# A change to a kernel

A Trainium2 kernel in raw Bass. Each change is traced through the code before it is run; then its result is given, and at the end why.

## The inputs

From the reference program:

~~~python
D_MODEL = 2048
BATCH = 1
SEQ = 512
DEPTH = 1
CHUNK = 64
Q_BLOCK = 128
HEAD_DIM = 128
N_HEADS_DIFF = D_MODEL // 256
DIFF_QK_DIM = HEAD_DIM // 2
N_HEADS_FOX = D_MODEL // 256
WIDTH_DIFF = N_HEADS_DIFF * HEAD_DIM
WIDTH_FOX = N_HEADS_FOX * HEAD_DIM
D_IN_PROJ = 3 * WIDTH_DIFF + 3 * WIDTH_FOX + N_HEADS_FOX
D_FF = 4 * D_MODEL
EPS = 1e-6
OFF_QA = WIDTH_DIFF
OFF_KA = 2 * WIDTH_DIFF
OFF_VA = 3 * WIDTH_DIFF
OFF_QB = 3 * WIDTH_DIFF + WIDTH_FOX
OFF_KB = 3 * WIDTH_DIFF + 2 * WIDTH_FOX
OFF_VB = 3 * WIDTH_DIFF + 3 * WIDTH_FOX
kernel_name = "hybrid_diff_fox_gated_block"
_drawn_inputs = setup_inputs
def setup_inputs(seed: int = 0) -> dict:
    key = jax.random.key(seed)
    ks = jax.random.split(key, 24)
    f32 = jnp.float32
    def dense(k, fan_in, fan_out):
        return jax.random.normal(k, (DEPTH, fan_in, fan_out), f32) * fan_in ** -0.5
    def gain(k, n):
        return 1.0 + 0.05 * jax.random.normal(k, (DEPTH, n), f32)
    def small(k, n, scale=0.01):
        return scale * jax.random.normal(k, (DEPTH, n), f32)
    return {
        "x": jax.random.normal(ks[0], (BATCH, SEQ, D_MODEL), f32),
        "norm_mix": gain(ks[1], D_MODEL),
        "w_in": dense(ks[2], D_MODEL, D_IN_PROJ),
        "b_forget": 2.0 + 0.5 * jax.random.normal(ks[3], (DEPTH, N_HEADS_FOX), f32),
        "qnorm_diff": gain(ks[4], DIFF_QK_DIM),
        "knorm_diff": gain(ks[5], DIFF_QK_DIM),
        "lambda_q1": small(ks[6], DIFF_QK_DIM, 0.1),
        "lambda_k1": small(ks[7], DIFF_QK_DIM, 0.1),
        "lambda_q2": small(ks[8], DIFF_QK_DIM, 0.1),
        "lambda_k2": small(ks[9], DIFF_QK_DIM, 0.1),
        "subln_diff": gain(ks[10], HEAD_DIM),
        "qnorm_fox": gain(ks[11], HEAD_DIM),
        "knorm_fox": gain(ks[12], HEAD_DIM),
        "w_branch_diff": dense(ks[13], WIDTH_DIFF, D_MODEL),
        "w_branch_fox": dense(ks[14], WIDTH_FOX, D_MODEL),
        "w_gate": dense(ks[15], D_MODEL, 2 * D_MODEL),
        "b_gate": small(ks[16], 2 * D_MODEL),
        "w_out": dense(ks[17], D_MODEL, D_MODEL),
        "norm_mlp": gain(ks[18], D_MODEL),
        "w_mlp_up": dense(ks[19], D_MODEL, D_FF),
        "w_mlp_down": dense(ks[20], D_FF, D_MODEL),
    }
def setup_inputs(seed=0):
    import zlib
    import numpy as np
    out = dict(_drawn_inputs(seed))
    spreads = {}
    factors = {'qnorm_diff': 3.07,
     'lambda_q1': 132.872,
     'lambda_k2': 166.166,
     'qnorm_fox': 6.37,
     'knorm_fox': 7.322,
     'b_gate': 24.169,
     'lambda_k1': 4.879}
    for name, (base, spread) in spreads.items():
        noise = np.random.default_rng([zlib.crc32(name.encode()), seed]).standard_normal(out[name].shape)
        drawn = base * np.exp(spread * noise) if base else spread * noise
        out[name] = __import__('jax').numpy.asarray(drawn.astype(out[name].dtype))
    for name, factor in factors.items():
        out[name] = (out[name] * factor).astype(out[name].dtype)
    return out
~~~

## The kernel

This version passes the check below. Parts that the changes do not touch are left out, as marked.

~~~python
import math
from contextlib import ExitStack
import concourse.bass as bass
from concourse import mybir
F32 = mybir.dt.float32
F32R = mybir.dt.float32r
I32 = mybir.dt.int32
ACT = mybir.ActivationFunctionType
ALU = mybir.AluOpType
P = 128
KU = 4
SPLITS = 4
RAWS = 4
LEAD = 3
EPS = 1e-6
RSQRT_MAGIC = 0x5F3759DF
RSQRT_STEPS = 12
SOFTMAX_STEPS = (14, 15, 17, 19)
TURN_STEPS = ((16, 17, 20, 22), (16, 17, 19, 21))
PV_STEPS = (23, 22)
NORM_STEPS = ((5, 8, 26), (6, 9))
NORM_LENGTHS = ((3, 4, 4), (4, 4))
NORM_INVERTS = ((1, 1, 2), (2, 2))
NORM_SIDES = ((0, 1, 0), (1, 0))
BIAS_STEP = 12
WARM = 10
X_GROUPS = ((0, 1), (1, 2), (2, 4), (4, 8), (8, 12), (12, 16))
VALUE_COLS = ((2048, 512), (2560, 512), (5120, 344), (5464, 344), (5808, 344))
MASKED = 1e30
LAMBDA_INIT = 0.8 - 0.6 * math.exp(-0.3 * 0)
def at_least(eng, sem, value):
    if not (isinstance(value, int) and value <= 0):
        eng.wait_ge(sem, value)
class Work:
    def __init__(self, unit, job, loop=0, units_per_turn=0, jobs_per_turn=0):
        assert units_per_turn % (2 * RAWS) == 0 and jobs_per_turn % 2 == 0
        self.unit, self.job = unit, job
        self.loop, self.upt, self.jpt = loop, units_per_turn, jobs_per_turn
    def then(self, units, jobs=1):
        return Work(self.unit + units, self.job + jobs, self.loop, self.upt, self.jpt)
    def units_done(self, n):
        return self.unit + n + self.loop * self.upt if self.upt else self.unit + n
    def loads(self, n):
        half = (self.unit + n) // 2
        v = 16 * (half // RAWS + 1)
        return v + self.loop * (16 * self.upt // 2 // RAWS) if self.upt else v
    def bank(self):
        return self.job % 2
def tile(tensor, m):
    return tensor[:, m] if isinstance(m, int) else tensor[:, bass.ds(m, 1)].rearrange("p a s -> p (a s)")
def norm_no(kind, which, i):
    first, final = isinstance(i, int) and i == 0, isinstance(i, int) and i == 7
# ... lines 53 to 57 left out
def build(nc, x, w_in, b_forget, w_branch_diff, w_branch_fox, w_gate, w_out, w_mlp_up, w_mlp_down,
          x_tiles, columns, out):
    _, S, D = x.shape
    assert x.shape[0] == 1 and w_in.shape[0] == 1 and S == 512
    DT = D // P
    TB = S // P
    HD = P
    WD, WF = w_branch_diff.shape[1], w_branch_fox.shape[1]
    H = WD // P
    NF = b_forget.shape[1]
    FF = w_mlp_up.shape[2]
    CH = FF // D
    JU = DT // KU
    BU = H // KU
    assert HD == P and WF == WD and NF == H == 8 and DT == 16 and CH * D == FF
    HALF = DT // 2
    PAIRS = FF // (2 * P)
    COLS = D // (2 * P)
    WINDOWS = PAIRS // COLS
    GROUPS = COLS * WINDOWS
    CLOSING = GROUPS - COLS
    EVENTS = GROUPS + COLS - 1
    BLOCKS = D // S
    VALUES = Work(0, 0)
    VU = len(VALUE_COLS) * DT
    HEADS = VALUES.then(VU, 0)
    HU, HJ = 4 * JU, 4
    QK_COLS = (0, WD, 3 * WD, 3 * WD + WF)
    TAIL = HEADS.then(H * HU, H * HJ)
    TAIL_GATES = (DT - 2, 2 * DT - 2, DT - 1, 2 * DT - 1)
    MERGE = TAIL.then(HU, HJ)
    MU, MJ = 2 * BU, 2
    PROJ = MERGE.then(DT * MU, DT * MJ)
    GATE_PAIRS = DT - 2
    GATE_UNITS = 4 * GATE_PAIRS
    PU = BLOCKS * DT
    ALL_UNITS = PROJ.unit + PU
    UPS = GATE_UNITS + PAIRS * 4
    outt = out[0].rearrange("(b p) d -> p b d", p=P)
    u_rows = nc.dram_tensor("u_rows", (PAIRS, P, 7 * 2 * P), F32, kind="Internal").ap()
    sum_rows = nc.dram_tensor("sum_rows", (COLS, P, 4 * 2 * P), F32, kind="Internal").ap()
    v_rows = nc.dram_tensor("v_rows", (S, WD + WF), F32, kind="Internal").ap()
    g_rows = nc.dram_tensor("g_rows", (2 * D, S), F32, kind="Internal").ap()
    with ExitStack() as ctx:
        def sb(name, shape, dt=F32):
            return ctx.enter_context(nc.sbuf_tensor(name, shape, dt))
        def sem(name):
            return ctx.enter_context(nc.semaphore(name))
        ident = sb("ident", [P, P])
# ... lines 107 to 124 left out
        r2 = sb("r2", [P, TB])
        def over(stack, name, shape, dt=F32):
            return stack.enter_context(nc.sbuf_tensor(name, shape, dt))
# ... lines 128 to 163 left out
        pair_hi = [t[:, 0:2 * 7 * P].rearrange("p (k i c) -> p k i c", k=2, i=7) for t in (hi_0, hi_1)]
        pair_lo = [t[:, 0:2 * 7 * P].rearrange("p (k i c) -> p k i c", k=2, i=7) for t in (lo_0, lo_1)]
# ... lines 166 to 179 left out
        def down_slice(e, a, l):
            return slots[e % 8][l][:, 2 * P * a:2 * P * (a + 1)]
        last_acts = [t[:, :].rearrange("p (i s) -> p i s", i=4) for t in (pad_46, pad_57)]
        def acts_of(s):
            return last_acts if s == 7 else (acts[:, 0:4], acts[:, 4:8])
# ... lines 185 to 212 left out
        jobs = [ctx.enter_context(nc.psum_tensor(f"job{i}", [P, S], F32)) for i in range(2)]
        scores = [ctx.enter_context(nc.psum_tensor(f"scores{i}", [P, S], F32)) for i in range(2)]
        turned = ctx.enter_context(nc.psum_tensor("turned", [P, S], F32))
        wide = ctx.enter_context(nc.psum_tensor("wide", [P, S], F32))
        stats = ctx.enter_context(nc.psum_tensor("stats", [P, S], F32))
        heads_out = ctx.enter_context(nc.psum_tensor("heads_out", [P, S], F32))
        bank_sets = [[scores[0], scores[1], turned, wide], [jobs[0], jobs[1], stats, heads_out]]
# ... lines 220 to 248 left out
        x2_loaded = [sem(f"x2_loaded{i}") for i in range(TB)]
        x2_stored = [sem(f"x2_stored{i}") for i in range(TB)]
# ... lines 251 to 256 left out
        (sums_first, sums_second, sums_ready, pair_hi_ready, pair_lo_ready, pair_used, c_first, c_second,
         c_third, c_fourth, c_ready, u_rectified, u_squared, p1_copied) = map(
            sem, ("sums_first sums_second sums_ready pair_hi_ready pair_lo_ready pair_used c_first c_second "
                  "c_third c_fourth c_ready u_rectified u_squared p1_copied").split())
        u_first, u_second, u_summed = sem("u_first"), sem("u_second"), sem("u_summed")
        slice_loaded = [sem(f"slice_loaded{i}") for i in range(8)]
        (slice_hi, slice_ready, part_stored, sum_loaded, total_ready, out_turned, out_scaled, out_added) = map(
            sem, ("slice_hi slice_ready part_stored sum_loaded total_ready out_turned out_scaled out_added").split())
        def down_unit(g, j):
            return UPS + 4 * g + j
        def crosses_end(g, j):
            return (g + 2 * j) % PAIRS == PAIRS - 1
        def down_loads(g, j):
            n = down_unit(g, j)
            return n * 8 + (32 - 8 * j) + 32 * sum(crosses_end(i, j) for i in range(g + 1))
        def out_loads(n):
            return 16 * (n // (2 * RAWS) + 1) if n >= 0 else 0
        def raw_flat(n, w):
            return raw[:, n // 2 % RAWS, KU * (n % 2):KU * (n % 2 + 1)].rearrange("p c s -> p (c s)")[:, 0:w]
        def in_early(work, n):
            return not work.upt and HEADS.unit <= work.unit + n < HEADS.unit + SPLITS
        def flat(split, n, w):
            return split[:, n % SPLITS].rearrange("p c s -> p (c s)")[:, 0:w]
        def head_hooks(step, u, i, work):
# ... lines 281 to 290 left out
        def _(sp):
            def load_half(work, half, source):
                slot = (work.unit // 2 + half) % RAWS
                at_least(sp, split_ready, work.units_done(2 * half) - 2 * RAWS + 2)
                sp.dma_start(raw[:, slot], source).then_inc(raw_loaded[slot], 16)
# ... lines 296 to 307 left out
            def load_x(group):
                k, end = X_GROUPS[group]
                sp.dma_start(main[:, k:end], x_tiles[k:end].rearrange("k p s -> p k s")).then_inc(x_loaded[group], 16)
# ... lines 311 to 333 left out
            def gate_pair_loads(i, odd):
                for j in range(4):
                    sp.wait_ge(pair_lo_ready, i * 8 + (odd * 4 + j - 3))
                    load_gates(i, odd, j)
# ... lines 338 to 348 left out
            def load_v(i, kind):
                at_least(sp, pv_ready, i * 2 + (kind - 1))
                sp.dma_start(v_tok[kind].rearrange("p (b d) -> p b d", b=TB),
                             vt[:, :, bass.ds(i * P + kind * WD, P)]).then_inc(v_loaded[kind], 16)
# ... lines 353 to 364 left out
            def head_loads(i):
                turn_loads(i, Work(HEADS.unit, HEADS.job, i, HU, HJ), w_in, lambda j: i * P + QK_COLS[j])
# ... lines 367 to 373 left out
            def merge_loads(work, m):
                load_job(work, w_branch_diff, m * P, halves=1)
                load_job(work.then(BU, 1), w_branch_fox, m * P, halves=1)
# ... lines 377 to 439 left out
            with sp.Fori(1, PAIRS) as p:
                for j in range(4):
                    sp.wait_ge(pair_lo_ready, p * 4 + (GATE_UNITS + j - 3))
                    load_pair(p, j)
            wd = w_mlp_down[0].rearrange("(s h p) c -> h p s c", h=2, p=P)
            def load_down(g, j):
                sp.wait_ge(pair_lo_ready, down_unit(g, j) - 3)
                at, cols_of = (g + 2 * j) % PAIRS, slice(2 * P * (g % COLS), 2 * P * (g % COLS + 1))
                for h in range(2):
                    into = pairs[j][:, :, 2 * h:2 * h + 2].rearrange("p k i c -> p k (i c)")
                    if crosses_end(g, j):
                        sp.dma_start(into[:, 0], wd[h, :, at, cols_of]).then_inc(pair_loaded[j], 16)
                        sp.dma_start(into[:, 1], wd[h, :, 0, cols_of]).then_inc(pair_loaded[j], 16)
                    else:
                        sp.dma_start(into, wd[h, :, at:at + 2, cols_of]).then_inc(pair_loaded[j], 16)
            def load_slice(e):
                sp.wait_ge(pair_used, UPS - 3 + e // 2 if e < 8 else down_unit(e - 8, 0) + 1)
                sp.wait_ge(u_stored, 16 * (e % PAIRS + 1))
                sp.dma_start(slots[e % 8][1].bitcast(F32), u_rows[e % PAIRS]).then_inc(slice_loaded[e % 8], 16)
            for g in range(GROUPS):
                for j in range(4):
                    load_down(g, j)
                    if g == 0 and j > 1:
                        load_slice(2 * j - 4)
                        load_slice(2 * j - 3)
                    if g == 1 and j == 0:
                        for e in range(4, 8):
                            load_slice(e)
                    if g > 0 and j == 1 and g + 7 < EVENTS:
                        load_slice(g + 7)
        @block.gpsimd
        def _(pool):
            pool.memset(ident[:, :], 0.0).then_inc(consts_ready, 1)
            pool.memset(ones[:, :], 1.0).then_inc(consts_ready, 1)
            pool.memset(causal[:, :], 0.0).then_inc(consts_ready, 1)
            pool.memset(halves[:, :], 1.0).then_inc(consts_ready, 1)
            pool.memset(one_half[:, :], 0.5).then_inc(consts_ready, 1)
# ... lines 477 to 486 left out
            pool.iota(spare[:, :], [[-1, S]], base=S - P, channel_multiplier=1,
                      allow_small_or_imprecise_dtypes=True).then_inc(dist_ready, 1)
            pool.wait_ge(dist_ready, 1)
            pool.tensor_scalar(side[:, 3], spare[:, :], 0.0, 1.0, ALU.max, ALU.mult).then_inc(dist_ready, 1)
# ... lines 491 to 510 left out
            def store_part(g):
                pool.wait_ge(c_ready, GATE_PAIRS + PAIRS + g + 1)
                into = sum_rows[g % COLS].rearrange("p (a s) -> p a s", a=4)
                if g < COLS:
                    pool.dma_start(into, blocks[:, 0:4]).then_inc(part_stored, 16)
                else:
                    pool.wait_ge(part_stored, 16 * g)
                    pool.dma_start(into, blocks[:, 0:4], accum_op=ALU.add).then_inc(part_stored, 16)
            def load_sum(g):
                at_least(pool, out_turned, g - CLOSING)
                pool.dma_start(sum_in[:, :, :], sum_rows[g % COLS].rearrange("p (a s) -> p a s", a=4)
                               ).then_inc(sum_loaded, 16)
            def add_out(g):
                pool.wait_ge(out_scaled, g - CLOSING + 1)
                q = g % COLS
                pool.dma_start(outt[:, :, 2 * P * q:2 * P * (q + 1)], out_tok[:, :, :], accum_op=ALU.add
                               ).then_inc(out_added, 16)
            for g in range(CLOSING):
                store_part(g)
            pool.wait_ge(part_stored, 16 * CLOSING)
            pool.wait_ge(u_stored, 16 * PAIRS)
            for b in range(TB):
                pool.wait_ge(x2_stored[b], 16 * BLOCKS)
            load_sum(CLOSING)
            for g in range(CLOSING, GROUPS):
                if g + 1 < GROUPS:
                    load_sum(g + 1)
                add_out(g)
            pool.wait_ge(out_added, 16 * COLS)
        @block.scalar
        def _(act):
            def round_unit(work, n):
                u = work.unit + n
                if not work.upt and u >= ALL_UNITS:
                    return
                slot, part = u // 2 % RAWS, KU * (u % 2)
                act.wait_ge(raw_loaded[slot], work.loads(n) + out_loads(u - PROJ.unit))
                if in_early(work, n):
                    act.wait_ge(pair_used, GATE_UNITS - 1)
                elif u - SPLITS in range(HEADS.unit, HEADS.unit + SPLITS) and not work.upt:
                    act.wait_ge(pair_used, GATE_UNITS)
                else:
                    at_least(act, unit_used, work.units_done(n + 1) - SPLITS)
                into = early_hi[u - HEADS.unit] if in_early(work, n) else w_hi[:, u % SPLITS]
                nc.scalar.activation(into, raw[:, slot, part:part + KU], ACT.Copy).then_inc(hi_ready, 1)
            def take_for_norm(kind, which, i, source, gain):
                n = norm_no(kind, which, i)
# ... lines 558 to 610 left out
            def load_x(group):
                k, end = X_GROUPS[group]
                act.dma_start(main[:, k:end], x_tiles[k:end].rearrange("k p s -> p k s")).then_inc(x_loaded[group], 16)
# ... lines 614 to 623 left out
            def gain_x(k):
                act.wait_ge(h_ready, k + 1)
                nc.scalar.activation(main[:, k], main[:, k], ACT.Copy, scale=cols[:, k:k + 1]).then_inc(gained, 1)
# ... lines 627 to 684 left out
            def round_pair(n, j, ready, pairs=pairs, pair_hi=pair_hi):
                act.wait_ge(sums_ready, n + 1)
                at_least(act, pair_used, ready)
                nc.scalar.activation(pair_hi[j % 2], pairs[j][:, :, 1:8], ACT.Copy).then_inc(pair_hi_ready, 1)
            def copy_p1(p, b, blocks):
                act.wait_ge(pair_used, p * 4 + 4)
                nc.scalar.activation(blocks[:, 2], bank_sets[b][3][:, 0:2 * P], ACT.Copy).then_inc(p1_copied, 1)
# ... lines 692 to 768 left out
            def round_merged(m, slot):
                act.wait_ge(merged_ready, m + 1)
                nc.scalar.activation(tile(a_hi, m), merged[slot], ACT.Copy).then_inc(m_hi, 1)
# ... lines 772 to 835 left out
            GU, GP = GATE_UNITS, GATE_PAIRS
# ... lines 837 to 845 left out
            def finish_pair(p):
                act.wait_ge(c_ready, p + (GP + 1))
                if isinstance(p, int) and p == 0:
                    for t in range(TB):
                        act.wait_ge(x2_stored[t], 16 * BLOCKS)
                    act.wait_ge(x2_turned, 4 * BLOCKS)
                else:
                    act.wait_ge(u_stored, p * 16)
                tiles = blocks[:, 0:4].rearrange("p (t i) s -> p i t s", i=2)
                nc.scalar.activation(u_blocks[:, 2:4], tiles[:, 0], ACT.Relu).then_inc(u_rectified, 1)
                nc.scalar.activation(u_blocks[:, 0:2], tiles[:, 1], ACT.Relu, scale=-1.0).then_inc(u_rectified, 1)
                act.wait_ge(u_rectified, p * 2 + 2)
                nc.scalar.activation(u_blocks[:, 0:4], u_blocks[:, 0:4], ACT.Square).then_inc(u_squared, 1)
            def store_u(p):
                act.wait_ge(u_summed, p + 1)
                into = u_rows[p] if isinstance(p, int) else u_rows[bass.ds(p, 1)].rearrange("a p c -> p (a c)")
                act.dma_start(into, u_blocks[:, 1:8].rearrange("p a s -> p (a s)")).then_inc(u_stored, 16)
            def up_pairs(i, first=False):
                for m in range(8):
                    n = i * 8 + (GU + m)
                    if not (first and m < 4):
                        round_pair(n, m % 4, n - 1)
                    if m == 1 and not first:
                        copy_p1(i * 2 + (GP - 1), 1, blocks)
                    if m == 5:
                        copy_p1(i * 2 + GP, 0, blocks)
                    if m == 0 and not first:
                        store_u(i * 2 - 2)
                    if m == 2 and not first:
                        finish_pair(i * 2 - 1)
                    if m == 4 and not first:
                        store_u(i * 2 - 1)
                    if m == 6:
                        finish_pair(i * 2)
            up_pairs(0, first=True)
            with act.Fori(1, PAIRS // 2) as i:
                up_pairs(i)
            def round_slice(e):
                act.wait_ge(slice_loaded[e % 8], 16 * (e // 8 + 1))
                hi, lo = slots[e % 8]
                nc.scalar.activation(hi, lo.bitcast(F32), ACT.Copy).then_inc(slice_hi, 1)
            def scale_out(g):
                act.wait_ge(out_turned, g - CLOSING + 1)
                at_least(act, out_added, 16 * (g - CLOSING))
                for b in range(TB):
                    last = nc.scalar.activation(out_tok[:, b], bank_sets[g % 2][b // 2][:, 2 * P * (b % 2):2 * P * (b % 2 + 1)],
                                                ACT.Copy, scale=r2[:, b:b + 1])
                last.then_inc(out_scaled, 1)
            round_slice(0)
            round_slice(1)
            for g in range(GROUPS):
                for j in range(4):
                    n = down_unit(g, j)
                    round_pair(n, j, n - 1)
                    if j == 0:
                        if g < 2:
                            store_u(PAIRS - 2 + g)
                        if g == CLOSING + 2:
                            act.wait_ge(r2_ready, 1)
                            act.wait_ge(u_stored, 16 * PAIRS)
                        if g >= CLOSING + 2:
                            scale_out(g - 2)
                    if j == 1:
                        if 2 <= g < CLOSING + 2:
                            act.wait_ge(part_stored, 16 * (g - 1))
                        at_least(act, total_ready, g - 1 - CLOSING)
                        copy_p1(GP + PAIRS + g - 1, (g - 1) % 2, blocks)
                    if g == 0 and j == 0:
                        round_slice(2)
                        round_slice(3)
                    if g == 0 and j == 1:
                        round_slice(4)
                        round_slice(5)
                    if g == 0 and j == 2:
                        finish_pair(PAIRS - 1)
                        round_slice(6)
                        round_slice(7)
                    if j == 3 and g + 8 < EVENTS:
                        round_slice(g + 8)
            act.wait_ge(total_ready, GROUPS - 1 - CLOSING)
            copy_p1(GP + PAIRS + GROUPS - 1, (GROUPS - 1) % 2, blocks)
            scale_out(GROUPS - 2)
            scale_out(GROUPS - 1)
        @block.vector
        def _(dve):
            def split_unit(work, n):
                u = work.unit + n
                if not work.upt and u >= ALL_UNITS:
                    return
                slot, part = u // 2 % RAWS, KU * (u % 2)
                dve.wait_ge(hi_ready, work.units_done(n + 1))
                hi, lo = w_hi[:, u % SPLITS], w_lo[:, u % SPLITS]
                if in_early(work, n):
                    hi, lo = early_hi[u - HEADS.unit], early_lo[u - HEADS.unit]
                nc.vector.tensor_tensor(lo, raw[:, slot, part:part + KU], hi.bitcast(F32),
                                        ALU.subtract).then_inc(split_ready, 1)
            def rsqrt(v, ready, count):
                bits = v[:, 5].bitcast(I32)
                steps = 0
                def step(instruction, wait=True):
                    nonlocal steps
                    steps += 1
                    instruction.then_inc(ready, 1)
                    if wait:
                        dve.wait_ge(ready, count + steps)
                step(nc.vector.tensor_scalar(v[:, 1], v[:, 0], -0.5, None, ALU.mult), wait=False)
                step(nc.vector.tensor_scalar(bits, v[:, 0].bitcast(I32), 1, None, ALU.logical_shift_right))
                step(nc.vector.tensor_scalar(bits, bits, -1, RSQRT_MAGIC, ALU.mult, ALU.add))
# ... lines 954 to 1056 left out
            def norm_step(kind, i, t, work):
                for which in range(3 - kind):
                    if t == NORM_STEPS[kind][which] + NORM_INVERTS[kind][which]:
                        invert_rms(kind, which, i)
# ... lines 1061 to 1137 left out
            def sum_pairs(n, j):
                t = pair_sets[j // 2]
                for i in range(2):
                    if isinstance(n, int) and n >= UPS:
                        dve.wait_ge(pair_loaded[j + i], down_loads((n - UPS) // 4, j + i))
                    else:
                        dve.wait_ge(pair_loaded[j + i], n * 8 + (32 - 8 * j))
                nc.vector.tensor_tensor(t[:, :, 4:6], t[:, :, 1:3], t[:, :, 0:1].broadcast_to([P, 4, 2, P]),
                                        ALU.add).then_inc(sums_first, 2)
                dve.wait_ge(sums_first, n + 2)
                nc.vector.tensor_tensor(t[:, :, 6], t[:, :, 4], t[:, :, 2], ALU.add).then_inc(sums_second, 2)
                dve.wait_ge(sums_second, n + 2)
                nc.vector.tensor_tensor(t[:, :, 7], t[:, :, 6], t[:, :, 3], ALU.add).then_inc(sums_ready, 2)
            def split_pair(n, j, pairs=pairs, pair_hi=pair_hi, pair_lo=pair_lo):
                dve.wait_ge(pair_hi_ready, n + 1)
                nc.vector.tensor_tensor(pair_lo[j % 2], pairs[j][:, :, 1:8], pair_hi[j % 2].bitcast(F32),
                                        ALU.subtract).then_inc(pair_lo_ready, 1)
            def halves_of(bank):
                return bank[:, :].rearrange("p (i s) -> p i s", i=2)
            def combine_early(p, b, blocks):
                p2_p6, p4_p5, p7_p3 = map(halves_of, bank_sets[b][0:3])
                dve.wait_ge(p1_copied, p + 1)
                nc.vector.tensor_tensor(blocks[:, 0:2], p2_p6, blocks[:, 2:3].broadcast_to([P, 2, 2 * P]),
                                        ALU.add).then_inc(c_first, 1)
                dve.wait_ge(c_first, p + 1)
                nc.vector.tensor_tensor(blocks[:, 4], blocks[:, 1], p7_p3[:, 0], ALU.add).then_inc(c_second, 1)
                nc.vector.tensor_tensor(blocks[:, 5], blocks[:, 1], p4_p5[:, 1], ALU.add).then_inc(c_third, 1)
                dve.wait_ge(c_second, p + 1)
                nc.vector.tensor_tensor(blocks[:, 2:4], p4_p5, blocks[:, 4:5].broadcast_to([P, 2, 2 * P]),
                                        ALU.add).then_inc(c_fourth, 1)
            def combine_late(p, b, blocks):
                p7_p3 = halves_of(bank_sets[b][2])
                dve.wait_ge(c_third, p + 1)
                nc.vector.tensor_tensor(blocks[:, 1], blocks[:, 5], p7_p3[:, 1], ALU.add).then_inc(c_ready, 1)
# ... lines 1172 to 1306 left out
            def combine_acts(s):
                plain, sums = acts_of(s)
                dve.wait_ge(acts_filled, s + 1)
                nc.vector.tensor_tensor(sums[:, 0:2], plain[:, 1:3], plain[:, 0:1].broadcast_to([P, 2, 2 * P]),
                                        ALU.subtract).then_inc(acts_first, 1)
                dve.wait_ge(acts_first, s + 1)
                nc.vector.scalar_tensor_tensor(sums[:, 2], sums[:, 1], -1.0, plain[:, 1], ALU.mult,
                                               ALU.subtract).then_inc(acts_second, 1)
                dve.wait_ge(acts_second, s + 1)
                nc.vector.scalar_tensor_tensor(sums[:, 3], sums[:, 2], -1.0, plain[:, 3], ALU.mult,
                                               ALU.subtract).then_inc(acts_ready, 1)
            def split_acts(s):
                plain, sums = acts_of(s)
                dve.wait_ge(h2_hi, s + 1)
                if s < 7:
                    nc.vector.tensor_tensor(h_slices[s][:, :, 1], acts[:, 1:8], h_slices[s][:, :, 0].bitcast(F32),
                                            ALU.subtract).then_inc(h2_ready, 1)
                else:
                    nc.vector.tensor_tensor(h_slices[s][:, 0:3, 1], plain[:, 1:4],
                                            h_slices[s][:, 0:3, 0].bitcast(F32), ALU.subtract)
                    nc.vector.tensor_tensor(h_slices[s][:, 3:7, 1], sums, h_slices[s][:, 3:7, 0].bitcast(F32),
                                            ALU.subtract).then_inc(h2_ready, 1)
            for q in range(BLOCKS):
                for u in range(DT):
# ... lines 1331 to 1346 left out
            GU, GP = GATE_UNITS, GATE_PAIRS
# ... lines 1348 to 1350 left out
            sum_pairs(GU + 2, 2)
            combine_acts(6)
            split_pair(GU + 2, 2)
            combine_acts(7)
            split_acts(6)
            split_pair(GU + 3, 3)
            split_acts(7)
            sum_pairs(GU + 4, 0)
            def sum_u(p):
                u = u_blocks
                dve.wait_ge(u_squared, p + 1)
                nc.vector.tensor_tensor(u[:, 4:6], u[:, 1:3], u[:, 0:1].broadcast_to([P, 2, 2 * P]),
                                        ALU.subtract).then_inc(u_first, 1)
                dve.wait_ge(u_first, p + 1)
                nc.vector.scalar_tensor_tensor(u[:, 6], u[:, 5], -1.0, u[:, 1], ALU.mult,
                                               ALU.subtract).then_inc(u_second, 1)
                dve.wait_ge(u_second, p + 1)
                nc.vector.scalar_tensor_tensor(u[:, 7], u[:, 6], -1.0, u[:, 3], ALU.mult,
                                               ALU.subtract).then_inc(u_summed, 1)
            def up_pairs(i, first=False):
                for m in range(8):
                    n = i * 8 + (GU + m)
                    if first and m < 4:
                        continue
                    split_pair(n, m % 4)
                    if m == 1:
                        combine_early(i * 2 + (GP - 1), 1, blocks)
                        combine_late(i * 2 + (GP - 1), 1, blocks)
                    if m == 5:
                        combine_early(i * 2 + GP, 0, blocks)
                        combine_late(i * 2 + GP, 0, blocks)
                    if m % 2 == 0:
                        sum_pairs(n + 2, (m + 2) % 4)
                    if m == 3:
                        sum_u(i * 2 - 1)
                    if m == 7:
                        sum_u(i * 2)
            up_pairs(0, first=True)
            dve.wait_ge(x2_squared, TB * BLOCKS)
            nc.vector.tensor_reduce(x2_ms[:, 0], x2_sums[:, :, :], mybir.AxisListType.X, ALU.add).then_inc(r2_step, 1)
            dve.wait_ge(r2_step, 1)
            nc.vector.tensor_scalar(x2_ms[:, 1], x2_ms[:, 0], 1.0 / D, EPS, ALU.mult, ALU.add).then_inc(r2_step, 1)
            dve.wait_ge(r2_step, 2)
            nc.vector.reciprocal(r2[:, :], x2_ms[:, 1]).then_inc(r2_ready, 1)
            with dve.Fori(1, PAIRS // 2) as i:
                up_pairs(i)
            def split_slice(e):
                dve.wait_ge(slice_hi, e + 1)
                hi, lo = slots[e % 8]
                nc.vector.tensor_tensor(lo, lo.bitcast(F32), hi.bitcast(F32), ALU.subtract).then_inc(slice_ready, 1)
            def total(g):
                dve.wait_ge(sum_loaded, 16 * (g - CLOSING + 1))
                dve.wait_ge(c_fourth, GP + PAIRS + g + 1)
                dve.wait_ge(c_ready, GP + PAIRS + g + 1)
                nc.vector.tensor_tensor(sum_in[:, 0:4:2], blocks[:, 0:4:2], sum_in[:, 0:4:2], ALU.add)
                nc.vector.scalar_tensor_tensor(sum_in[:, 1:4:2], blocks[:, 1:4:2], -1.0, sum_in[:, 1:4:2], ALU.mult,
                                               ALU.subtract).then_inc(total_ready, 1)
            split_slice(0)
            split_slice(1)
            for g in range(GROUPS):
                p = GP + PAIRS + g - 1
                for j in range(4):
                    n = down_unit(g, j)
                    split_pair(n, j)
                    if g == 0 and j == 1:
                        split_slice(4)
                    if j == 1:
                        combine_early(p, (g - 1) % 2, blocks)
                        combine_late(p, (g - 1) % 2, blocks)
                        if g > CLOSING:
                            total(g - 1)
                    if g == 0 and j == 2:
                        split_slice(5)
                    if j % 2 == 0 and n + 2 < down_unit(GROUPS, 0):
                        sum_pairs(n + 2, (j + 2) % 4)
                    if g == 0 and j == 0:
                        split_slice(2)
                        split_slice(3)
                    if g == 0 and j == 3:
                        split_slice(6)
                        split_slice(7)
                        sum_u(PAIRS - 1)
                    if j == 3 and g + 8 < EVENTS:
                        split_slice(g + 8)
            combine_early(GP + PAIRS + GROUPS - 1, (GROUPS - 1) % 2, blocks)
            combine_late(GP + PAIRS + GROUPS - 1, (GROUPS - 1) % 2, blocks)
            total(GROUPS - 1)
        @block.tensor
        def _(pe):
            def job(work, act_hi, act_lo, first_tile=0, units=JU, before_unit=None):
                result = jobs[work.bank()]
                for n in range(units):
                    if before_unit is not None:
                        before_unit(n)
                    pe.wait_ge(split_ready, work.units_done(n + 1))
                    slot = (work.unit + n) % SPLITS
                    high, low = w_hi[:, slot], w_lo[:, slot]
                    if in_early(work, n):
                        high, low = early_hi[n], early_lo[n]
                    for k in range(KU):
                        f = first_tile + n * KU + k
                        nc.tensor.matmul(result[:, :], high[:, k], act_hi[:, f], start=(n == 0 and k == 0),
                                         stop=False)
                        nc.tensor.matmul(result[:, :], high[:, k], act_lo[:, f], start=False, stop=False)
                        done = nc.tensor.matmul(result[:, :], low[:, k], act_hi[:, f], start=False,
                                                stop=(n == units - 1 and k == KU - 1))
                    done.then_inc(unit_used, 1)
            def turn_squares(n, squared):
                at_least(pe, eps_ready, n)
# ... lines 1460 to 1705 left out
            def up_slice(s, a, l):
                return h_slices[s][:, a, l]
            def up_unit(n, j, b, slices_wait=False, at=0, slice_of=up_slice):
                pe.wait_ge(pair_lo_ready, n + 1)
                for k in range(2):
                    s = at + 2 * j + k
                    if slices_wait:
                        pe.wait_ge(h2_ready, s + 1)
                    for a, w, bank, half in products:
                        into = bank_sets[b][bank][:, 2 * P * half:2 * P * (half + 1)]
                        high, low = pair_hi[j % 2][:, k, w], pair_lo[j % 2][:, k, w]
                        first = j == 0 and k == 0 and half == 0
                        nc.tensor.matmul(into, high, slice_of(s, a, 0), start=first, stop=False,
                                         skip_group_check=True)
                        nc.tensor.matmul(into, high, slice_of(s, a, 1), start=False, stop=False,
                                         skip_group_check=True)
                        done = nc.tensor.matmul(into, low, slice_of(s, a, 0), start=False,
                                                stop=(j == 3 and k == 1), skip_group_check=True)
                done.then_inc(pair_used, 1)
            def up_pairs(i, first=False):
                for m in range(8):
                    if m == 0:
                        pe.wait_ge(acts_filled, 6) if first else pe.wait_ge(c_ready, i * 2 + (GATE_PAIRS - 1))
                    if m == 4:
                        pe.wait_ge(acts_filled, 8) if first else pe.wait_ge(c_ready, i * 2 + GATE_PAIRS)
                    up_unit(i * 8 + (GATE_UNITS + m), m % 4, m // 4, slices_wait=first and m < 4)
                    if first and m == 0:
                        turn_x2(3)
            up_pairs(0, first=True)
            with pe.Fori(1, PAIRS // 2) as i:
                up_pairs(i)
            def turn_out(g):
                pe.wait_ge(total_ready, g - CLOSING + 1)
                for b in range(TB):
                    for i in range(2):
                        at = 2 * P * (b % 2) + P * i
                        last = nc.tensor.transpose(bank_sets[g % 2][b // 2][:, at:at + P],
                                                   sum_in[:, 2 * (b // 2) + 1 - i, P * (b % 2):P * (b % 2 + 1)],
                                                   ident[:, :])
                last.then_inc(out_turned, 1)
            for g in range(GROUPS):
                pe.wait_ge(c_ready, GATE_PAIRS + PAIRS + g - 1)
                at_least(pe, out_scaled, g - 1 - CLOSING)
                for j in range(4):
                    if g > CLOSING and j == 3:
                        turn_out(g - 1)
                    pe.wait_ge(slice_ready, g + 2 * j + 2)
                    up_unit(down_unit(g, j), j, g % 2, at=g, slice_of=down_slice)
            turn_out(GROUPS - 1)
INPUTS = ["x", "w_in", "b_forget", "w_branch_diff", "w_branch_fox", "w_gate", "w_out", "w_mlp_up", "w_mlp_down"]
def kernel(**inputs):
    import numpy as np
    import concourse.bacc as bacc
    from concourse.bass_utils import run_bass_kernel_spmd
    nc = bacc.Bacc("TRN2", target_bir_lowering=False, num_devices=1)
    arrays, args = {}, []
    rows = {name: np.asarray(inputs[name])[0] for name in (
        "norm_mix", "norm_mlp", "b_gate", "subln_diff", "qnorm_fox", "knorm_fox", "qnorm_diff", "knorm_diff",
        "lambda_q1", "lambda_q2", "lambda_k1", "lambda_k2")}
    columns = [rows[name].reshape(-1, P) for name in ("norm_mix", "norm_mlp", "b_gate", "subln_diff", "qnorm_fox",
                                                      "knorm_fox")]
    columns += [np.concatenate([rows[first], rows[second]]).reshape(1, P) for first, second in (
        ("qnorm_diff", "qnorm_diff"), ("knorm_diff", "knorm_diff"), ("lambda_q1", "lambda_q2"),
        ("lambda_k1", "lambda_k2"))]
    laid_out = {name: np.asarray(inputs[name]) for name in INPUTS}
    laid_out["x_tiles"] = laid_out["x"][0].T.reshape(-1, P, laid_out["x"].shape[1])
    laid_out["columns"] = np.concatenate(columns).T
    for name, value in laid_out.items():
        a = np.ascontiguousarray(value)
        arrays[f"in_{name}"] = a
        args.append(nc.dram_tensor(f"in_{name}", a.shape, mybir.dt.from_np(a.dtype), kind="ExternalInput").ap())
    shape = arrays["in_x"].shape
    args.append(nc.dram_tensor("out", shape, F32, kind="ExternalOutput").ap())
    build(nc, *args)
    result = run_bass_kernel_spmd(nc, [arrays], core_ids=[0])
    return result.results[0]["out"]
~~~

## The check

Each version is built for the chip and then run in the instruction-level simulator with its race detector on. The run must end, and the outputs must be finite and agree with the reference within bounds. A version can fail by a data race, a semaphore race, a deadlock, NaN or inf, wrong values, a read of memory that it has not written, or a refusal by the build. The simulator fills memory that was never written with NaN and refuses most reads of bytes that still belong to an earlier tile. The race detector takes semaphore waits and drains, with what follows from them, as order. Queue order serves between TensorE's matmuls and transposes, except in the row-tile case below; on another engine it does not order a compute instruction's write after an earlier compute instruction's read, whatever the distance. It also counts as data races, when nothing orders them, two engines on one PSUM bank and 32-partition quadrant, reads included; two matmuls from different row tiles of one tiling mode into one bank and quadrant; and two Pool instructions in which different Q7 cores both read or both write the same 16 partitions, the cores being counted from each operand's start partition. A wait on an engine's compute instruction covers its earlier compute instructions. Most reads of SBUF or PSUM bytes last written under another tensor's name are refused, padding included.

## Change 1, to the kernel above

~~~diff
--- before.py
+++ after.py
@@ -260,8 +260,14 @@
                   "c_third c_fourth c_ready u_rectified u_squared p1_copied").split())
         u_first, u_second, u_summed = sem("u_first"), sem("u_second"), sem("u_summed")
         slice_loaded = [sem(f"slice_loaded{i}") for i in range(8)]
-        (slice_hi, slice_ready, part_stored, sum_loaded, total_ready, out_turned, out_scaled, out_added) = map(
-            sem, ("slice_hi slice_ready part_stored sum_loaded total_ready out_turned out_scaled out_added").split())
+        (slice_hi, slice_ready, part_stored, sum_loaded, total_ready, out_turned, out_scaled, out_added,
+         last_done) = map(
+            sem, ("slice_hi slice_ready part_stored sum_loaded total_ready out_turned out_scaled out_added "
+                  "last_done").split())
+        x2_last = pad_46[:, :].rearrange("p (b c) -> p b c", b=TB)
+        LAST, LAST_COLS = GROUPS - 1, slice(D - 2 * P, D)
+        last_bank = [t[:, 0:2 * P] for t in (bank_sets[1 - LAST % 2][2], bank_sets[1 - LAST % 2][3],
+                                             bank_sets[LAST % 2][0], bank_sets[LAST % 2][3])]
         def down_unit(g, j):
             return UPS + 4 * g + j
         def crosses_end(g, j):
@@ -459,14 +465,21 @@
             for g in range(GROUPS):
                 for j in range(4):
                     load_down(g, j)
-                    if g == 0 and j > 1:
-                        load_slice(2 * j - 4)
-                        load_slice(2 * j - 3)
+                    if g == 0 and j > 0:
+                        load_slice(2 * j - 2)
+                        load_slice(2 * j - 1)
                     if g == 1 and j == 0:
-                        for e in range(4, 8):
-                            load_slice(e)
+                        load_slice(6)
+                        load_slice(7)
                     if g > 0 and j == 1 and g + 7 < EVENTS:
                         load_slice(g + 7)
+                    if g == COLS and j == 3:
+                        for b in range(TB):
+                            sp.wait_ge(x2_stored[b], 16 * BLOCKS)
+                        sp.dma_start(x2_last, outt[:, :, LAST_COLS]).then_inc(x2_loaded[0], 16)
+            for b in range(0, TB, 2):
+                sp.wait_ge(x2_added, 4 * BLOCKS + b + 1)
+                sp.dma_start(outt[:, b, LAST_COLS], x2_last[:, b]).then_inc(x2_stored[b], 16)
         @block.gpsimd
         def _(pool):
             pool.memset(ident[:, :], 0.0).then_inc(consts_ready, 1)
@@ -535,8 +548,8 @@
             for g in range(CLOSING, GROUPS):
                 if g + 1 < GROUPS:
                     load_sum(g + 1)
-                add_out(g)
-            pool.wait_ge(out_added, 16 * COLS)
+                    add_out(g)
+            pool.wait_ge(out_added, 16 * (COLS - 1))
         @block.scalar
         def _(act):
             def round_unit(work, n):
@@ -897,35 +910,39 @@
                 for j in range(4):
                     n = down_unit(g, j)
                     round_pair(n, j, n - 1)
+                    if g == 0 and j < 3:
+                        round_slice(2 * j + 2)
+                        round_slice(2 * j + 3)
+                    if g == 0 and j == 3:
+                        copy_p1(GP + PAIRS - 1, 1, blocks)
                     if j == 0:
-                        if g < 2:
-                            store_u(PAIRS - 2 + g)
+                        if 1 <= g <= 2:
+                            store_u(PAIRS - 3 + g)
                         if g == CLOSING + 2:
                             act.wait_ge(r2_ready, 1)
                             act.wait_ge(u_stored, 16 * PAIRS)
                         if g >= CLOSING + 2:
                             scale_out(g - 2)
-                    if j == 1:
+                    if g == 1 and j == 1:
+                        finish_pair(PAIRS - 1)
+                    if g > 0 and j == 1:
                         if 2 <= g < CLOSING + 2:
                             act.wait_ge(part_stored, 16 * (g - 1))
                         at_least(act, total_ready, g - 1 - CLOSING)
                         copy_p1(GP + PAIRS + g - 1, (g - 1) % 2, blocks)
-                    if g == 0 and j == 0:
-                        round_slice(2)
-                        round_slice(3)
-                    if g == 0 and j == 1:
-                        round_slice(4)
-                        round_slice(5)
-                    if g == 0 and j == 2:
-                        finish_pair(PAIRS - 1)
-                        round_slice(6)
-                        round_slice(7)
-                    if j == 3 and g + 8 < EVENTS:
-                        round_slice(g + 8)
-            act.wait_ge(total_ready, GROUPS - 1 - CLOSING)
-            copy_p1(GP + PAIRS + GROUPS - 1, (GROUPS - 1) % 2, blocks)
-            scale_out(GROUPS - 2)
-            scale_out(GROUPS - 1)
+                    if (g > 0 and j == 2 if g < 2 else j == 3) and g + 7 + (g > 1) < EVENTS:
+                        round_slice(g + 7 + (g > 1))
+                    if g == 1 and j == 3:
+                        round_slice(9)
+            act.wait_ge(total_ready, LAST - CLOSING)
+            act.wait_ge(last_done, 1)
+            nc.scalar.activation(blocks[:, 2], bank_sets[LAST % 2][3][:, 0:2 * P], ACT.Copy).then_inc(p1_copied, 1)
+            scale_out(LAST - 1)
+            for b in range(1, TB, 2):
+                act.wait_ge(x2_added, 4 * BLOCKS + b + 1)
+                act.dma_start(outt[:, b, LAST_COLS], x2_last[:, b]).then_inc(x2_stored[b], 16)
+            for b in range(TB):
+                act.wait_ge(x2_stored[b], 16 * BLOCKS + 16)
         @block.vector
         def _(dve):
             def split_unit(work, n):
@@ -1354,8 +1371,8 @@
             combine_acts(7)
             split_acts(6)
             split_pair(GU + 3, 3)
+            sum_pairs(GU + 4, 0)
             split_acts(7)
-            sum_pairs(GU + 4, 0)
             def sum_u(p):
                 u = u_blocks
                 dve.wait_ge(u_squared, p + 1)
@@ -1367,7 +1384,7 @@
                 dve.wait_ge(u_second, p + 1)
                 nc.vector.scalar_tensor_tensor(u[:, 7], u[:, 6], -1.0, u[:, 3], ALU.mult,
                                                ALU.subtract).then_inc(u_summed, 1)
-            def up_pairs(i, first=False):
+            def up_pairs(i, first=False, last=False):
                 for m in range(8):
                     n = i * 8 + (GU + m)
                     if first and m < 4:
@@ -1383,7 +1400,7 @@
                         sum_pairs(n + 2, (m + 2) % 4)
                     if m == 3:
                         sum_u(i * 2 - 1)
-                    if m == 7:
+                    if m == 7 and not last:
                         sum_u(i * 2)
             up_pairs(0, first=True)
             dve.wait_ge(x2_squared, TB * BLOCKS)
@@ -1392,8 +1409,9 @@
             nc.vector.tensor_scalar(x2_ms[:, 1], x2_ms[:, 0], 1.0 / D, EPS, ALU.mult, ALU.add).then_inc(r2_step, 1)
             dve.wait_ge(r2_step, 2)
             nc.vector.reciprocal(r2[:, :], x2_ms[:, 1]).then_inc(r2_ready, 1)
-            with dve.Fori(1, PAIRS // 2) as i:
+            with dve.Fori(1, PAIRS // 2 - 1) as i:
                 up_pairs(i)
+            up_pairs(PAIRS // 2 - 1, last=True)
             def split_slice(e):
                 dve.wait_ge(slice_hi, e + 1)
                 hi, lo = slots[e % 8]
@@ -1405,6 +1423,9 @@
                 nc.vector.tensor_tensor(sum_in[:, 0:4:2], blocks[:, 0:4:2], sum_in[:, 0:4:2], ALU.add)
                 nc.vector.scalar_tensor_tensor(sum_in[:, 1:4:2], blocks[:, 1:4:2], -1.0, sum_in[:, 1:4:2], ALU.mult,
                                                ALU.subtract).then_inc(total_ready, 1)
+            def combine(p, b):
+                combine_early(p, b, blocks)
+                combine_late(p, b, blocks)
             split_slice(0)
             split_slice(1)
             for g in range(GROUPS):
@@ -1412,29 +1433,58 @@
                 for j in range(4):
                     n = down_unit(g, j)
                     split_pair(n, j)
-                    if g == 0 and j == 1:
-                        split_slice(4)
-                    if j == 1:
-                        combine_early(p, (g - 1) % 2, blocks)
-                        combine_late(p, (g - 1) % 2, blocks)
-                        if g > CLOSING:
-                            total(g - 1)
-                    if g == 0 and j == 2:
-                        split_slice(5)
-                    if j % 2 == 0 and n + 2 < down_unit(GROUPS, 0):
-                        sum_pairs(n + 2, (j + 2) % 4)
                     if g == 0 and j == 0:
                         split_slice(2)
                         split_slice(3)
-                    if g == 0 and j == 3:
+                    if g == 0 and j == 1:
+                        sum_pairs(n + 1, 2)
+                        split_slice(4)
+                        split_slice(5)
+                    if g == 0 and j == 2:
                         split_slice(6)
                         split_slice(7)
+                    if g == 0 and j == 3:
+                        combine(p, 1)
+                        sum_pairs(n + 1, 0)
+                        sum_u(PAIRS - 2)
+                    if g > 0 and j == 1:
+                        combine(p, (g - 1) % 2)
+                        if g > CLOSING:
+                            total(g - 1)
+                    if g == 1 and j == 3:
                         sum_u(PAIRS - 1)
-                    if j == 3 and g + 8 < EVENTS:
+                    if g > 0 and j % 2 == 0 and n + 2 < down_unit(GROUPS, 0):
+                        sum_pairs(n + 2, (j + 2) % 4)
+                    if g == 1 and j == 2:
+                        split_slice(8)
+                    if g > 0 and j == 3 and g + 8 < EVENTS:
                         split_slice(g + 8)
-            combine_early(GP + PAIRS + GROUPS - 1, (GROUPS - 1) % 2, blocks)
-            combine_late(GP + PAIRS + GROUPS - 1, (GROUPS - 1) % 2, blocks)
-            total(GROUPS - 1)
+            p = GP + PAIRS + LAST
+            p2_p6, p4_p5, p7_p3 = map(halves_of, bank_sets[LAST % 2][0:3])
+            dve.wait_ge(p1_copied, p + 1)
+            dve.wait_ge(last_done, 3)
+            nc.vector.tensor_tensor(blocks[:, 0:2], p2_p6, blocks[:, 2:3].broadcast_to([P, 2, 2 * P]),
+                                    ALU.add).then_inc(c_first, 1)
+            dve.wait_ge(c_first, p + 1)
+            dve.wait_ge(sum_loaded, 16 * COLS)
+            nc.vector.tensor_tensor(sum_in[:, 0:2], sum_in[:, 0:2], blocks[:, 0:2], ALU.add).then_inc(c_second, 1)
+            dve.wait_ge(last_done, 5)
+            nc.vector.tensor_tensor(blocks[:, 4], blocks[:, 1], p7_p3[:, 0], ALU.add).then_inc(c_third, 1)
+            dve.wait_ge(c_second, p + 1)
+            nc.vector.tensor_tensor(sum_in[:, 1], sum_in[:, 1], p7_p3[:, 1], ALU.add)
+            dve.wait_ge(c_third, p + 1)
+            nc.vector.tensor_tensor(sum_in[:, 2:4], sum_in[:, 2:4], blocks[:, 4:5].broadcast_to([P, 2, 2 * P]),
+                                    ALU.add).then_inc(c_fourth, 1)
+            dve.wait_ge(c_fourth, p + 1)
+            dve.wait_ge(last_done, 7)
+            nc.vector.tensor_tensor(sum_in[:, 2], sum_in[:, 2], p4_p5[:, 0], ALU.add).then_inc(total_ready, 1)
+            nc.vector.scalar_tensor_tensor(sum_in[:, 1:4:2], p4_p5[:, 1:2].broadcast_to([P, 2, 2 * P]), -1.0,
+                                           sum_in[:, 1:4:2], ALU.mult, ALU.subtract).then_inc(total_ready, 1)
+            dve.wait_ge(x2_loaded[0], 16 * (BLOCKS + 1))
+            for b in range(TB):
+                dve.wait_ge(out_turned, LAST - CLOSING + b + 1)
+                nc.vector.scalar_tensor_tensor(x2_last[:, b], last_bank[b], r2[:, b:b + 1], x2_last[:, b], ALU.mult,
+                                               ALU.add).then_inc(x2_added, 1)
         @block.tensor
         def _(pe):
             def job(work, act_hi, act_lo, first_tile=0, units=JU, before_unit=None):
@@ -1750,8 +1800,26 @@
                     if g > CLOSING and j == 3:
                         turn_out(g - 1)
                     pe.wait_ge(slice_ready, g + 2 * j + 2)
-                    up_unit(down_unit(g, j), j, g % 2, at=g, slice_of=down_slice)
-            turn_out(GROUPS - 1)
+                    if down_unit(g, j) + 1 < down_unit(GROUPS, 0):
+                        up_unit(down_unit(g, j), j, g % 2, at=g, slice_of=down_slice)
+            pe.wait_ge(pair_lo_ready, down_unit(GROUPS, 0))
+            for n in (6, 0, 1, 4, 5, 2, 3):
+                a, w, bank, half = products[n]
+                into = bank_sets[LAST % 2][bank][:, 2 * P * half:2 * P * (half + 1)]
+                for k in range(2):
+                    high, low = pair_hi[1][:, k, w], pair_lo[1][:, k, w]
+                    rights = [down_slice(LAST + 6 + k, a, l) for l in range(2)]
+                    nc.tensor.matmul(into, high, rights[0], start=False, stop=False, skip_group_check=True)
+                    nc.tensor.matmul(into, high, rights[1], start=False, stop=False, skip_group_check=True)
+                    done = nc.tensor.matmul(into, low, rights[0], start=False, stop=(k == 1), skip_group_check=True)
+                done.then_inc(last_done, 1)
+            for i in (1, 0):
+                pe.wait_ge(total_ready, LAST - CLOSING + 2 - i)
+                for b in range(TB):
+                    last = nc.tensor.transpose(last_bank[b][:, P * i:P * (i + 1)],
+                                               sum_in[:, 2 * (b // 2) + 1 - i, P * (b % 2):P * (b % 2 + 1)], ident[:, :])
+                    if i == 0:
+                        last.then_inc(out_turned, 1)
 INPUTS = ["x", "w_in", "b_forget", "w_branch_diff", "w_branch_fox", "w_gate", "w_out", "w_mlp_up", "w_mlp_down"]
 def kernel(**inputs):
     import numpy as np
~~~

### Trace

1. Hunks in order.
- Setup: semaphore `last_done`, view `x2_last` on `pad_46`, `LAST` = 31, `last_bank` = turned, wide, jobs[0], heads_out.
- SP: slices 0 to 5 load earlier, `x2_last` loads at g=8, and final stores go out for b=0 and 2.
- Pool: `add_out(31)` is dropped and the final wait becomes 16*7.
- ACT: copy, finish, store and `round_slice` are reordered for g=0 and 1, with a new tail.
- DVE: `sum_pairs(GU+4)` moves, i=15 is peeled without `sum_u(30)`, g=0 and 1 are reordered, and the last combine is written out with an in-place output add.
- PE: unit 311 is split by product and the final transposes are split into i=1, then i=0.

2. Constants: PAIRS=32, COLS=8, GROUPS=32, CLOSING=24, EVENTS=39, GATE_UNITS=56, GP=14, UPS=184, down_unit(g,j)=184+4g+j, end 312.

3. Moved `sum_pairs(60,0)`. It needs pairs 0 and 1 of p=1, whose loads wait pair_lo_ready 57 and 58. Splits 56 to 59 precede it, so both waits are met. It touches pair set 0, not what `split_acts(7)` reads.

4. Peeled i=15. At m=6, `sum_pairs(184,0)` now takes the `down_loads` branch. down_loads(0,0)=184*8+32, and down_loads(0,1)=185*8+24 is the same number. The old formula gives 184*8+32 for both. The loop covers 1 to 14, then 15, so the counts hold.

5. Does g=0 deadlock?
- SP: load_down(0,1) waits pair_lo 182, then slices 0,1 wait pair_used 181. Slices 2,3 follow pair_lo 183 and pair_used 182. Slices 4,5 follow 184 and 183. Slices 6,7 follow load_down(1,0), pair_lo 185, and pair_used 184.
- ACT: pair 184, slices 2,3, pair 185, slices 4,5, pair 186, slices 6,7, pair 187, copy 45.
- DVE: split 184, slices 2,3, split 185, `sum_pairs(186,2)`, slices 4,5, split 186, slices 6,7, split 187, combine 45, `sum_pairs(188,0)`, `sum_u(30)`.
- Slices 6,7 need only split 184. Round 186 needs sums_ready 187, given after split 185, and pair_used 185. PE unit 184 needs c_ready 45 (combine 44) and slice_ready 2. No cycle.

6. Is `blocks` overwritten early by copy 45? `finish_pair(30)` reads it and then waits u_rectified 62 on ACT itself, which orders the read before the later copy. Its c_ready 45 wait covers combine 44.

7. g=1. ACT: round 188, `store_u(30)` (u_summed 31, from DVE at g=0 j=3), round 189, `finish_pair(31)` (c_ready 46, u_stored 496 = 31 stores), copy 46, round 190, slice 8, round 191, slice 9. DVE: split 188, sums 190, split 189, combine 46, split 190, sums 192, slice 8, split 191, `sum_u(31)`, slice 9. PE at g=1 waits c_ready 46, given at g=0. Slice 9 loads after load_down(2,1), pair_lo 190, and pair_used 189, both met before round 191. PE at g=1 j=3 needs slice_ready 9 and at g=2 j=3 needs 10; both arrive. `store_u(31)` falls at g=2, and event 31 is loaded at g=24.

8. Middle trip g=8: `x2_last` is loaded after all x2_stored reach 64. The view is [P,4,256], the same as the slice of `outt`. Its old readers on DVE, `combine_acts(7)` and `split_acts(7)`, lie before splits SP has already waited on. DMA writes it under `pad_46` and DVE reads that name. Whether another live tensor shares those bytes is in left-out lines; nothing printed shows one. Columns 1792 to 2047 are untouched by `add_out(24..30)`.

9. Last unit, g=31 j=3: 311+1<312 is false, so `up_unit` is skipped after `turn_out(30)` and slice_ready 39. The new loop waits pair_lo 312, uses pair_hi[1] and slices 37, 38 with start False, continuing the groups. The `products` table is left out; the waits fit order bank 0, 1, 2, 3. last_done 1 frees heads_out for ACT, 3 jobs[0], 5 stats, 7 jobs[1]. Each reader waits until PE has finished that bank. The missing pair_used 312 has no remaining waiter: the last copy waits last_done and copy 76 waits 308.

10. Last arithmetic. Old: block 0 = b0, block 1 = b1+p5+p3, block 2 = b1+p7+first of p4_p5, block 3 = b1+p7+second; the odd totals are negated. New: `sum_in[0:2]` gains b0,b1, [1] gains p3, [2:4] gain blocks[4], [2] gains the first half, and the odd ones become -second-sum. The totals and signs are identical. Every DVE instruction has at most one PSUM tensor, as required.

11. Hazards there. `blocks[:,0:2]` is overwritten after `total(30)` read it: ACT waits total_ready 7 before the copy, and DVE waits p1_copied 78. `blocks[:,4]`: `total(30)` waited c_fourth. Reading `sum_in[1]` waits c_second 78; the [2:4] add waits c_third; later ones wait c_fourth 78, which covers the uncounted [1] add. `load_sum(31)` waits out_turned 7, and DVE waits sum_loaded 128.

12. Transposes. total_ready is 7 from the totals, then 8 and 9. i=1 waits 8 and reads indices 0 and 2, both final; DVE then writes 1 and 3, disjoint. i=0 waits 9. PE writes turned, wide, jobs[0], heads_out while DVE reads jobs[1] and ACT `scale_out(30)` reads scores[0], scores[1]: no common bank. The readers of turned and wide (combine 77's counterpart for g=30, and the copy that it waits for) ended before. Correction: that combine is p=76; it ended before total_ready 7. jobs[0] and heads_out were consumed before total_ready 8.

13. Output. out_turned goes 8 to 11, and DVE waits 8+b, so it reads bank b while PE writes only later ones. In-place multiply by r2 and add x2 matches the old scale plus accumulate. x2_added 17 to 20 gates SP (17,19) and ACT (18,20); its earlier count of 16 is in left-out code, consistent with x2_squared's TB*BLOCKS. x2_loaded[0] at 80 presumes four prior loads, also unseen.

14. Semaphore race on x2_stored? Pool waits 64 before the sum loads; the fifth increment follows sum_loaded 128, so it is ordered. ACT waits 80 on all four. Pool waits out_added 112 = 7 adds, and `scale_out(30)` needs 96. Both are met.

15. Weighing: no printed line gives a fault. The riskiest new access is the transpose into jobs[0] and heads_out while DVE finishes; `pe.wait_ge(total_ready, LAST - CLOSING + 2 - i)` closes it. The residue is the hidden placement of `pad_46` and the hidden counts of x2_added and x2_loaded[0]. The forecast is a pass.

Verdict before the run: it passes the check (chance of passing: 80 in 100).

### Result

The version passed the check. It also gave the right result on a Trainium2 chip.

## Why change 1 passed

A near version failed with a data race:

~~~text
PsumBankConflict: PSUM bank conflict (core 0): DVE READ(stats) and the earlier PE WRITE(stats) both use PSUM bank 6, partitions 0-31, and nothing orders them: the earlier instruction is PE instruction #18211 and engine DVE is only synchronized with PE instructions through #18193.
Prior Instruction I-17708 :  PE Matmult out=[dt.float32@stats_set+256:[[512, 128], [1, 256]]] in=[dt.float32r@h_46_set+5120:[[7168, 128], [1, 256]], dt.float32r@lo_1_set+1024:[[2048, 128], [1, 128]]] start_tensor_calc=False stop_tensor_calc=True tile_size=(128, 128) tile_position=(0, 0)  update:S[last_done]++1
[cut]
~~~

From that version to this one (the hunks that bear on the fault; one other is left out):

~~~diff
--- before.py
+++ after.py
@@ -1466,21 +1467,18 @@
                                     ALU.add).then_inc(c_first, 1)
             dve.wait_ge(c_first, p + 1)
-            dve.wait_ge(last_done, 4)
-            nc.vector.tensor_tensor(blocks[:, 4], blocks[:, 1], p7_p3[:, 0], ALU.add).then_inc(c_second, 1)
+            dve.wait_ge(sum_loaded, 16 * COLS)
+            nc.vector.tensor_tensor(sum_in[:, 0:2], sum_in[:, 0:2], blocks[:, 0:2], ALU.add).then_inc(c_second, 1)
             dve.wait_ge(last_done, 5)
-            nc.vector.tensor_tensor(blocks[:, 5], blocks[:, 1], p4_p5[:, 1], ALU.add).then_inc(c_third, 1)
+            nc.vector.tensor_tensor(blocks[:, 4], blocks[:, 1], p7_p3[:, 0], ALU.add).then_inc(c_third, 1)
             dve.wait_ge(c_second, p + 1)
-            dve.wait_ge(last_done, 6)
-            nc.vector.tensor_tensor(blocks[:, 2:4], p4_p5, blocks[:, 4:5].broadcast_to([P, 2, 2 * P]),
+            nc.vector.tensor_tensor(sum_in[:, 1], sum_in[:, 1], p7_p3[:, 1], ALU.add)
+            dve.wait_ge(c_third, p + 1)
+            nc.vector.tensor_tensor(sum_in[:, 2:4], sum_in[:, 2:4], blocks[:, 4:5].broadcast_to([P, 2, 2 * P]),
                                     ALU.add).then_inc(c_fourth, 1)
-            dve.wait_ge(sum_loaded, 16 * COLS)
             dve.wait_ge(c_fourth, p + 1)
-            nc.vector.tensor_tensor(sum_in[:, 0:4:2], blocks[:, 0:4:2], sum_in[:, 0:4:2], ALU.add).then_inc(total_ready, 1)
-            dve.wait_ge(c_third, p + 1)
             dve.wait_ge(last_done, 7)
-            nc.vector.tensor_tensor(blocks[:, 1], blocks[:, 5], p7_p3[:, 1], ALU.add).then_inc(c_ready, 1)
-            dve.wait_ge(c_ready, p + 1)
-            nc.vector.scalar_tensor_tensor(sum_in[:, 1:4:2], blocks[:, 1:4:2], -1.0, sum_in[:, 1:4:2], ALU.mult,
-                                           ALU.subtract).then_inc(total_ready, 1)
+            nc.vector.tensor_tensor(sum_in[:, 2], sum_in[:, 2], p4_p5[:, 0], ALU.add).then_inc(total_ready, 1)
+            nc.vector.scalar_tensor_tensor(sum_in[:, 1:4:2], p4_p5[:, 1:2].broadcast_to([P, 2, 2 * P]), -1.0,
+                                           sum_in[:, 1:4:2], ALU.mult, ALU.subtract).then_inc(total_ready, 1)
             dve.wait_ge(x2_loaded[0], 16 * (BLOCKS + 1))
             for b in range(TB):
@@ -1806,5 +1804,5 @@
                         up_unit(down_unit(g, j), j, g % 2, at=g, slice_of=down_slice)
             pe.wait_ge(pair_lo_ready, down_unit(GROUPS, 0))
-            for n in (6, 0, 1, 4, 3, 2, 5):
+            for n in (6, 0, 1, 4, 5, 2, 3):
                 a, w, bank, half = products[n]
                 into = bank_sets[LAST % 2][bank][:, 2 * P * half:2 * P * (half + 1)]
~~~

The riskiest place is the last down unit. DVE now begins combining while PE is still running the remaining products, so DVE must not read a PSUM bank that PE still writes.

In the near version the order was `(6, 0, 1, 4, 3, 2, 5)`, and DVE read `p7_p3[:, 0]` (bank `stats`) after `dve.wait_ge(last_done, 4)`. Of the two products that write `stats`, that wait covers only product 4, the first half. Product 5, at `stats_set+256`, came last. The message fits: PE #18211 against DVE synchronized through #18193 is 18 matmuls, three products of six each (3, 2, 5). The printed part does not show the DVE instruction, but the add into `blocks[:, 4]` is the only read of `stats` between the waits for 4 and 5. The columns differ and the bank is the same. The check's rule and the Trainium skill's PSUM page both forbid two engines on one bank and quadrant.

This version runs `for n in (6, 0, 1, 4, 5, 2, 3)`, so both writers of `stats` finish by the fifth increment, and `dve.wait_ge(last_done, 5)` precedes both reads of it. `jobs[0]` is read after 3 and `jobs[1]` after 7. The in-place adds on `sum_in` give the same totals, ordered by `c_second`, `c_third` and `c_fourth`.

The trace in hindsight. The forecast was right. Step 9 decided it: "last_done 1 frees heads_out for ACT, 3 jobs[0], 5 stats, 7 jobs[1]", with each reader waiting for its whole bank. Steps 10 to 12 closed the new arithmetic and the transposes. Step 9 rested on the left-out `products` table; the near run's `stats_set+256` and its gap of 18 matmuls support the mapping for product 5. Steps 8 and 13 left open the placement of `pad_46` and the earlier counts of `x2_added` and `x2_loaded[0]`; the pass shows no fault from them in the simulator, and the chip run gave the right result. The trace named the transposes as the riskiest access, while the near failure lay in the products before them.

To carry over. When a combine is started before all products of a unit are done, list for each PSUM bank the last product that writes any half of it, and check that the first reader's wait covers that product.
